# A change to a kernel

A Trainium2 kernel in Tile. Each change is traced through the code before it is run; then its result is given, and at the end why.

## The inputs

From the reference program:

~~~python
D_MODEL = 1024
BATCH = 1
SEQ = 1024
DEPTH = 2
CHUNK = 64
N_META = 16
N_MIXERS = 2
N_FOX = (DEPTH + 1) // 2
N_RWKV = DEPTH // 2
D_INNER = D_MODEL
FOX_HEAD_DIM = 64
FOX_HEADS = D_INNER // FOX_HEAD_DIM
Q_BLOCK = 128
FOX_IN = 4 * D_INNER + FOX_HEADS
RWKV_HEAD = 64
RWKV_HEADS = D_INNER // RWKV_HEAD
LORA_W = 64
LORA_A = 64
RWKV_IN = 4 * D_INNER + LORA_W + LORA_A
NORM_EPS = 1e-6
GN_EPS = 64e-5
DECAY_SCALE = math.exp(-0.5)
kernel_name = 'fox_rwkv7_meta_hybrid'
_drawn_inputs = setup_inputs
def setup_inputs(seed: int = 0) -> dict:
    key = jax.random.key(seed)
    ks = jax.random.split(key, 20)
    f32 = jnp.float32
    D = D_MODEL
    nrm = lambda kk, shape, s: jax.random.normal(kk, shape, f32) * s
    return {
        'x': nrm(ks[0], (BATCH, SEQ, D), 1.0),
        'meta_tokens': nrm(ks[1], (N_META, D), 1.0),
        'norm_pre': 1.0 + nrm(ks[2], (DEPTH, D), 0.02),
        'norm_post': 1.0 + nrm(ks[3], (DEPTH, D), 0.02),
        'fox_w_in': nrm(ks[4], (N_FOX, D, FOX_IN), D ** -0.5),
        'fox_b_f': jax.random.uniform(ks[5], (N_FOX, FOX_HEADS), f32, 1.0, 5.0),
        'fox_w_out': nrm(ks[6], (N_FOX, D_INNER, D), D_INNER ** -0.5),
        'rwkv_w_in': nrm(ks[7], (N_RWKV, D, RWKV_IN), D ** -0.5),
        'rwkv_mu': jax.random.uniform(ks[8], (N_RWKV, RWKV_IN), f32, 0.0, 1.0),
        'rwkv_w0': -0.5 + nrm(ks[9], (N_RWKV, D_INNER), 0.5),
        'rwkv_w_up': nrm(ks[10], (N_RWKV, LORA_W, D_INNER), 0.5 * LORA_W ** -0.5),
        'rwkv_a0': nrm(ks[11], (N_RWKV, D_INNER), 0.1),
        'rwkv_a_up': nrm(ks[12], (N_RWKV, LORA_A, D_INNER), 0.5 * LORA_A ** -0.5),
        'rwkv_k_k': 0.85 + nrm(ks[13], (N_RWKV, D_INNER), 0.05),
        'rwkv_k_a': 1.0 + nrm(ks[14], (N_RWKV, D_INNER), 0.05),
        'rwkv_r_k': nrm(ks[15], (N_RWKV, RWKV_HEADS, RWKV_HEAD), 0.1),
        'rwkv_ln_w': 1.0 + nrm(ks[16], (N_RWKV, D_INNER), 0.02),
        'rwkv_ln_b': nrm(ks[17], (N_RWKV, D_INNER), 0.02),
        'rwkv_w_out': nrm(ks[18], (N_RWKV, D_INNER, D), D_INNER ** -0.5),
    }
def setup_inputs(seed=0):
    import zlib
    import numpy as np
    out = dict(_drawn_inputs(seed))
    spreads = {}
    factors = {}
    for name, (base, spread) in spreads.items():
        noise = np.random.default_rng([zlib.crc32(name.encode()), seed]).standard_normal(out[name].shape)
        drawn = base * np.exp(spread * noise) if base else spread * noise
        out[name] = __import__('jax').numpy.asarray(drawn.astype(out[name].dtype))
    for name, factor in factors.items():
        out[name] = (out[name] * factor).astype(out[name].dtype)
    return out
~~~

## The kernel

This version passes the check below. Parts that the changes do not touch are left out, as marked.

~~~python
import math
from contextlib import ExitStack
import concourse.bass as bass
import concourse.tile as tile
from concourse import mybir
from concourse._compat import with_exitstack
from concourse.masks import make_identity
F32 = mybir.dt.float32
F32R = mybir.dt.float32r
AF = mybir.ActivationFunctionType
ALU = mybir.AluOpType
AX = mybir.AxisListType
PSUM = bass.MemoryType.PSUM
P = 128
D = 1024
KT = D // P
META = 16
SEQ = 1024
L = SEQ + META
NT = (L + P - 1) // P
LP = NT * P
NH = 16
HD = 64
NP = NH // 2
NORM_EPS = 1e-6
GN_EPS = 64e-5
DECAY = math.exp(-0.5)
NEG = -1.0e30
FCH = ((0, 384), (384, 384), (768, 272))
HV = ((0, 528, 48, ((0, 5), (5, 4))), (528, 512, 0, ((0, 4), (4, 4))))
MB = 5
MC = 9
LAG = 2
QCH = ((0, 256), (256, 256), (512, 256), (768, 272))
def drive(*streams):
    live = [[g, float(total), 0.0] for g, total in streams if g is not None]
    while live:
        live.sort(key=lambda s: s[2] / s[1])
        s = live[0]
        try:
            next(s[0])
            s[2] += 1
        except StopIteration:
            live.pop(0)
def seq(*gens):
    for g in gens:
        yield from g
def run(*gens):
    for _ in seq(*gens):
        pass
@with_exitstack
def fox_rwkv_kernel(
# ... lines 53 to 56 left out
    rwkv_k_a, rwkv_r_k, rwkv_ln_w, rwkv_ln_b, rwkv_w_out,
    out, dbg=None,
):
    nc = tc.nc
    pe, act, dve, pool, sp = nc.tensor, nc.scalar, nc.vector, nc.gpsimd, nc.sync
    dram = ctx.enter_context(tc.tile_pool(name="dram", bufs=1, space=bass.MemoryType.DRAM))
    h1_dram = dram.tile([L, D], F32, tag="h1", name="h1")
    zf_dram = dram.tile([NP, P, L], F32, tag="zf", name="zf")
    zr_dram = dram.tile([NP, P, SEQ], F32, tag="zr", name="zr")
    const = ctx.enter_context(tc.tile_pool(name="const", bufs=1, reuse_waits="tile"))
    ident = const.tile([P, P], F32, tag="ident", name="ident")
    make_identity(nc, ident)
    act.preload_act_table_set("natural_log_exp_and_others")
    eps_t = const.tile([P, 1], F32, tag="eps", name="eps")
    pool.memset(eps_t, NORM_EPS)
    ones = const.tile([P, P], F32, tag="ones", name="ones")
    pool.memset(ones, 1.0)
    zeros = const.tile([P, P], F32, tag="zeros", name="zeros")
    pool.memset(zeros, 0.0)
    wp = ctx.enter_context(tc.tile_pool(name="w", bufs=2, reuse_waits="tile"))
    def tok(i):
        return min(P, L - i * P)
    def rstd_of(pool_, ss, n, tag):
        r = pool_.tile([P, 1], F32, tag=tag, name=tag)
        act.activation(r[:n], ss[:n], AF.Ln, bias=eps_t[:n], scale=1.0 / D)
        act.activation(r[:n], r[:n], AF.Exp, scale=-0.5)
        return r
    def u_tile(tiles, banks, small, h, n, gB, parts):
        sq, un = tiles
        ss = small.tile([P, 1], F32, tag="ss", name="ss")
# ... lines 87 to 89 left out
        for half in range(2):
            pt = banks[half]()
            for j in range(4):
                k = half * 4 + j
                pe.transpose(pt[:, j, :n], un[:n, k * P : (k + 1) * P], ident[:n, :n])
            ks = slice(half * 4, half * 4 + 4)
            for a, b, dst in parts:
                hi, lo = dst(0, ks), dst(1, ks)
                act.activation(hi, pt[:, :, a:b], AF.Copy)
                dve.tensor_tensor(out=lo, in0=pt[:, :, a:b], in1=hi.bitcast(F32), op=ALU.subtract)
    def bcast_row(row_ap):
        return row_ap.partition_broadcast(P)
    def load_w(w_in, col, name):
        hi = wp.tile([P, KT, P], F32R, tag="whi", name="whi")
        lo = wp.tile([P, KT, P], F32R, tag="wlo", name="wlo")
        wv = w_in[0, :, col : col + P].rearrange("(k p) f -> p k f", p=P)
        for k0 in range(0, KT, 4):
            ks = slice(k0, k0 + 4)
            raw = wp.tile([P, 4, P], F32, tag="wraw", name="wraw")
            sp.dma_start(raw, wv[:, ks, :])
            act.activation(hi[:, ks, :], raw, AF.Copy)
            pool.tensor_tensor(out=lo[:, ks, :], in0=raw, in1=hi[:, ks, :].bitcast(F32), op=ALU.subtract)
        return hi, lo
    def proj_chunk(ps, w, u, cols, width):
        hi, lo = w
        n = 0
        for a, b in ((hi, u[0]), (hi, u[1]), (lo, u[0])):
            for k in range(KT):
                pe.matmul(ps[:, :width], a[:, k, :], b[:, k, cols : cols + width], start=n == 0, stop=n == 3 * KT - 1)
                n += 1
                if n % 6 == 0:
                    yield
    fx = ExitStack()
    fps = ctx.enter_context(ExitStack())
    pj = fps.enter_context(tc.tile_pool(name="fpj", bufs=2, space=PSUM, reuse_waits="tile"))
    pst = fps.enter_context(tc.tile_pool(name="fst", bufs=2, space=PSUM, reuse_waits="tile"))
    pmx = fps.enter_context(tc.tile_pool(name="fmx", bufs=1, space=PSUM, reuse_waits="tile"))
    pmisc = fps.enter_context(tc.tile_pool(name="fms", bufs=1, space=PSUM, reuse_waits="tile"))
    up = fx.enter_context(tc.tile_pool(name="u", bufs=1, reuse_waits="tile"))
    fset = fx.enter_context(tc.tile_pool(name="fset", bufs=1, reuse_waits="tile"))
    vp = fx.enter_context(tc.tile_pool(name="fv", bufs=3, reuse_waits="tile"))
    ep = fx.enter_context(tc.tile_pool(name="fe", bufs=LAG + 1, reuse_waits="tile"))
    sp2 = fx.enter_context(tc.tile_pool(name="fs", bufs=2, reuse_waits="tile"))
    uF = [up.tile([P, KT, L], F32R, tag=f"u{n}", name=f"u{n}") for n in ("hi", "lo")]
    NS = 4
    QX, QY, KX, KY = [None] * NS, [None] * NS, [None] * NS, [None] * NS
    def set_tile(nm, s, dt=F32R):
        return fset.tile([P, LP], dt, tag=f"{nm}{s}", name=f"{nm}{s}")
    rows2 = fset.tile([P, 1], F32, tag="rows2", name="rows2")
    pool.affine_select(out=rows2, in_=ones[:, 0:1], pattern=[[0, 1]], compare_op=ALU.is_ge, fill=0.0,
                       base=-66, channel_multiplier=1)
    cmask = fset.tile([P, P], F32, tag="cmask", name="cmask")
    pool.affine_select(out=cmask, in_=zeros, pattern=[[-1, P]], compare_op=ALU.is_ge, fill=NEG,
                       base=0, channel_multiplier=1)
    def head_set(s):
        QX[s], QY[s], KX[s], KY[s] = (set_tile(nm, s) for nm in ("qx", "qy", "kx", "ky"))
        act.activation(QX[s][64:68, :], ones[64:68, 0:1].to_broadcast([4, LP]), AF.Copy)
        dve.tensor_copy(KX[s][64:68, :], rows2[64:68, :].to_broadcast([4, LP]))
        dve.tensor_copy(QX[s][0:64, L:LP], zeros[0:64, : LP - L])
        dve.tensor_copy(KX[s][0:64, L:LP], zeros[0:64, : LP - L])
        dve.tensor_copy(KY[s][:, L:LP], zeros[:, : LP - L])
    gB = set_tile("ky", 3, F32)[:, :D]
    act.dma_start(gB, bcast_row(norm_pre[0]))
    for i in range(NT):
        n = tok(i)
        h = set_tile(("qx", "qy", "kx")[i % 3], 2, F32)[:, :D]
        if i == 0:
            sp.dma_start(h[:META], meta_tokens)
            sp.dma_start(h[META:P], x[0, 0 : P - META])
        else:
            sp.dma_start(h[:n], x[0, i * P - META : i * P - META + n])
        banks = (lambda: pst.tile([P, 4, P], F32, tag="st", name="tp"),
                 lambda: pmisc.tile([P, 4, P], F32, tag="pv", name="tp", bufs=2))
        tiles = (set_tile("ky", 2, F32)[:, :D], set_tile(("qx", "qy")[i % 2], 3, F32)[:, :D])
        u_tile(tiles, banks, sp2, h, n, gB, [(0, n, lambda q, ks, c=slice(i * P, i * P + n): uF[q][:, ks, c])])
    bf = fset.tile([NH, 1], F32, tag="bf", name="bf")
    act.dma_start(bf, fox_b_f[0].rearrange("(p o) -> p o", o=1))
    cb_dram = dram.tile([NH, 2, L], F32, tag="cb", name="cb")
    w = (wp.tile([P, KT, P], F32R, tag="whi", name="whi"), wp.tile([P, KT, P], F32R, tag="wlo", name="wlo"))
    wv = fox_w_in[0, :, 4 * D : 4 * D + NH].rearrange("(k p) f -> p k f", p=P)
    for k0 in range(0, KT, 4):
        ks = slice(k0, k0 + 4)
        raw = wp.tile([P, 4, P], F32, tag="wraw", name="wraw")
        pool.memset(raw, 0.0)
        sp.dma_start(raw[:, :, :NH], wv[:, ks, :])
        act.activation(w[0][:, ks, :], raw, AF.Copy)
        pool.tensor_tensor(out=w[1][:, ks, :], in0=raw, in1=w[0][:, ks, :].bitcast(F32), op=ALU.subtract)
    xb = vp.tile([P, NT, P], F32R, tag="vv", name="xb").rearrange("p a b -> p (a b)").bitcast(F32)[:NH, :L]
    for c0, cw in FCH:
        ps = pj.tile([P, 512], F32, tag="pj", name="pj")
        run(proj_chunk(ps, w, uF, c0, cw))
        dve.tensor_scalar(out=xb[:, c0 : c0 + cw], in0=ps[:NH, :cw], scalar1=bf, scalar2=None, op0=ALU.add)
    e = sp2.tile([P, L], F32, tag="zb", name="lf")[:NH, :]
    dve.scalar_tensor_tensor(out=e, in0=xb, scalar=-1.0, in1=xb, op0=ALU.mult, op1=ALU.min)
    act.activation(e, e, AF.Exp)
    act.activation(e, e, AF.Ln, bias=1.0)
    dve.tensor_scalar(out=xb, in0=xb, scalar1=0.0, scalar2=None, op0=ALU.min)
    dve.tensor_tensor(out=e, in0=e, in1=xb, op=ALU.subtract)
    one_r = sp2.tile([P, L], F32, tag="zb", name="one_r")[:NH, :]
    dve.memset(one_r, 1.0)
    dve.tensor_tensor_scan(out=xb, data0=one_r, data1=e, initial=0.0, op0=ALU.mult, op1=ALU.add)
    cbs = [vp.tile([P, NT, P], F32R, tag="vv", name="cb").rearrange("p a b -> p (a b)")[:NH, :L] for _ in range(2)]
    dve.tensor_copy(cbs[0], xb)
    dve.tensor_tensor(out=cbs[1], in0=xb, in1=cbs[0].bitcast(F32), op=ALU.subtract)
    for r in range(2):
        sp.dma_start(cb_dram[:, r, :], cbs[r].bitcast(F32))
    VV, ZB = {}, {}
    def proj_v(p):
        w = load_w(fox_w_in, 2 * D + p * P, "v")
        for hh in range(2):
            VV[2 * p + hh] = vp.tile([P, NT, P], F32R, tag="vv", name="vv")
        for c0, cw in FCH:
            ps = pj.tile([P, 512], F32, tag="pj", name="pj")
            yield from proj_chunk(ps, w, uF, c0, cw)
            vt = sp2.tile([P, 3 * P], F32, tag="vt", name="vt")
            if cw < 3 * P:
                pool.memset(vt[:, cw:], 0.0)
            act.activation(vt[:, :cw], ps[:, :cw], AF.Copy)
            pt = pj.tile([P, 4, P], F32, tag="pj", name="vtp")
            for j in range(3):
                pe.transpose(pt[:, j, :], vt[:, j * P : (j + 1) * P], ident)
            gs = slice(c0 // P, c0 // P + 3)
            for hh in range(2):
                vv = VV[2 * p + hh]
                src = pt[:, :3, hh * HD : (hh + 1) * HD]
                hi, lo = vv[:, gs, hh * HD : (hh + 1) * HD], vv[:, gs, HD - hh * HD : P - hh * HD]
                act.activation(hi, src, AF.Copy)
                dve.tensor_tensor(out=lo, in0=src, in1=hi.bitcast(F32), op=ALU.subtract)
    def proj_g(p):
        w = load_w(fox_w_in, 3 * D + p * P, "g")
        for c0, cw in FCH:
            ps = pj.tile([P, 512], F32, tag="pj", name="pj")
            yield from proj_chunk(ps, w, uF, c0, cw)
            s = sp2.tile([P, 3 * P], F32, tag="sg", name="sg")[:, :cw]
            act.activation(s, ps[:, :cw], AF.Exp, scale=-1.0)
            act.activation(s, s, AF.Ln, bias=1.0)
            act.activation(s, s, AF.Exp, scale=-1.0)
            dve.tensor_tensor(out=s, in0=ps[:, :cw], in1=s, op=ALU.mult)
            pool.tensor_tensor(out=s, in0=s, in1=ZB[p][:, c0 : c0 + cw], op=ALU.mult)
            sp.dma_start(zf_dram[p, :, c0 : c0 + cw], s)
    def proj_k(p):
        sets = [(2 * p + hh) % NS for hh in range(2)]
        w = load_w(fox_w_in, D + p * P, "k")
        for c0, cw in FCH:
            ps = pj.tile([P, 512], F32, tag="pj", name="pj")
            yield from proj_chunk(ps, w, uF, c0, cw)
            c = slice(c0, c0 + cw)
            for hh, s in enumerate(sets):
                src = ps[hh * HD : (hh + 1) * HD, :cw]
                act.activation(KX[s][0:64, c], src, AF.Copy)
                act.activation(KY[s][64:128, c], src, AF.Copy)
                dve.tensor_tensor(out=KY[s][0:64, c], in0=src, in1=KX[s][0:64, c].bitcast(F32), op=ALU.subtract)
        for hh, s in enumerate(sets):
            sp.dma_start(KX[s][64:66, :L].bitcast(F32), cb_dram[2 * p + hh])
    def proj_q(p):
        sets = [(2 * p + hh) % NS for hh in range(2)]
        w = load_w(fox_w_in, p * P, "q")
        for c0, cw in FCH:
            ps = pj.tile([P, 512], F32, tag="pj", name="pj")
            yield from proj_chunk(ps, w, uF, c0, cw)
            c = slice(c0, c0 + cw)
            for hh, s in enumerate(sets):
                src = ps[hh * HD : (hh + 1) * HD, :cw]
                act.activation(QX[s][0:64, c], src, AF.Copy, scale=0.125)
                act.activation(QY[s][0:64, c], src, AF.Copy, scale=0.125)
                dve.scalar_tensor_tensor(out=QY[s][64:128, c], in0=src, scalar=0.125,
                                         in1=QX[s][0:64, c].bitcast(F32), op0=ALU.mult, op1=ALU.subtract)
    def head_max(h):
        s = h % NS
        qx, kx = QX[s], KX[s]
        off = sp2.tile([P, 3, NT], F32, tag="off", name="off")
        mx = sp2.tile([P, NT], F32, tag="mx", name="mx")
        junk = sp2.tile([P, P], F32, tag="jk", name="jk")
        for qt in range(NT):
            wd = min(L, (qt + 1) * P)
            d0 = qt * P
            lhs = qx[0:66, d0 : d0 + P]
            for j, n0 in enumerate(range(0, wd, 512)):
                n1 = min(wd, n0 + 512)
                ps = pmx.tile([P, 512], F32, tag="mx", name="psmx")
                pe.matmul(ps[:, : n1 - n0], lhs, kx[0:66, n0:n1], start=True, stop=True)
                o1 = min(n1, d0) - n0
                if o1:
                    dve.tensor_reduce(out=off[:, j, qt : qt + 1], in_=ps[:, :o1], axis=AX.X, op=ALU.max)
                if n1 > d0:
                    dw = wd - d0
                    dve.tensor_tensor_reduce(out=junk[:, :dw], in0=ps[:, o1 : o1 + dw], in1=cmask[:, :dw], scale=1.0,
                                             scalar=off[:, j, qt : qt + 1] if o1 else -3.0e38,
                                             op0=ALU.add, op1=ALU.max, accum_out=mx[:, qt : qt + 1])
                yield
        dve.tensor_tensor(out=mx[:, 4:], in0=mx[:, 4:], in1=off[:, 0, 4:], op=ALU.max)
        dve.tensor_tensor(out=mx[:, 8:], in0=mx[:, 8:], in1=off[:, 1, 8:], op=ALU.max)
        pt = pmx.tile([P, 512], F32, tag="mx", name="pmt")
        pe.transpose(pt[:NT, :P], mx, ident)
        mr = sp2.tile([NT, 2, P], F32R, tag="mr", name="mr")
        act.activation(mr[:, 0, :], pt[:NT, :P], AF.Copy, scale=-1.0)
        dve.scalar_tensor_tensor(out=mr[:, 1, :], in0=pt[:NT, :P], scalar=-1.0, in1=mr[:, 0, :].bitcast(F32),
                                 op0=ALU.mult, op1=ALU.subtract)
        for r in range(2):
            sp.dma_start(qx[66 + r : 67 + r, :].bitcast(F32), mr[:, r, :].bitcast(F32))
    def head_main(h):
        s = h % NS
        p, hh = divmod(h, 2)
        qx, qy, kx, ky = QX[s], QY[s], KX[s], KY[s]
        if hh == 0:
            ZB[p] = sp2.tile([P, L], F32, tag="zb", name="zb")
        r0 = hh * HD
        rs = slice(r0, r0 + HD)
        os_ = slice(HD - r0, P - r0)
        def scores(c, kt):
            q0, qw = c["q0"], c["qw"]
            kn = min(P, L - kt * P)
            o = max(0, kt * P - q0)
            w = qw - o
            cs = slice(q0 + o, q0 + qw)
            ks = slice(kt * P, kt * P + P)
            ps = pst.tile([P, 512], F32, tag="st", name="st")
            pe.matmul(ps[:, :w], ky[:, ks], qy[:, cs], start=True, stop=False)
            pe.matmul(ps[:, :w], kx[0:68, ks], qx[0:68, cs], start=False, stop=True)
            if kt == 0:
                c["acc"] = sp2.tile([P, 272], F32, tag="acc", name="acc")
            acc = c["acc"]
            ex = ep.tile([P, 272], F32, tag="ex", name="ex") if kt else acc
            eh = ep.tile([P, 272], F32R, tag="eh", name="eh")
            el = ep.tile([P, 272], F32R, tag="el", name="el")
            act.activation(ex[:kn, :w], ps[:kn, :w], AF.Exp)
            if kt * P < q0:
                act.activation(eh[:kn, :w], ex[:kn, :w], AF.Copy)
            else:
                dw = min(P, w)
                pool.affine_select(out=ex[:kn, :dw], in_=ex[:kn, :dw], pattern=[[1, dw]],
                                   compare_op=ALU.is_ge, fill=0.0, base=0, channel_multiplier=-1)
                dve.tensor_copy(eh[:kn, :w], ex[:kn, :w])
            dve.tensor_tensor(out=el[:kn, :w], in0=ex[:kn, :w], in1=eh[:kn, :w].bitcast(F32), op=ALU.subtract)
            if kt:
                pool.tensor_tensor(out=acc[:kn, o:qw], in0=acc[:kn, o:qw], in1=ex[:kn, :w], op=ALU.add)
            return eh, el, kn, o, w
        def values(c, kt, eh, el, kn, o, w):
            q0, qw, nk = c["q0"], c["qw"], c["nk"]
            if kt == 0:
                c["po"] = pmisc.tile([P, 512], F32, tag="pv", name="pv", bufs=2)
            po = c["po"]
            for n, e in enumerate((eh, el)):
                pe.matmul(po[:, o:qw], VV[h][:kn, kt, :], e[:kn, :w],
                          start=kt == 0 and n == 0, stop=kt == nk - 1 and n == 1)
        def finish(c):
            q0, qw, po = c["q0"], c["qw"], c["po"]
            pl = pmisc.tile([P, 512], F32, tag="ms", name="ms")
            pe.matmul(pl[:, :qw], ones, c["acc"][:, :qw], start=True, stop=True)
            rl = sp2.tile([P, 272], F32, tag="rl", name="rl")
            act.activation(rl[rs, :qw], pl[rs, :qw], AF.Ln)
            act.activation(rl[rs, :qw], rl[rs, :qw], AF.Exp, scale=-1.0)
            ol = sp2.tile([P, 272], F32, tag="ol", name="ol")
            act.activation(ol[rs, :qw], po[os_, :qw], AF.Copy)
            dve.tensor_tensor(out=ol[rs, :qw], in0=po[rs, :qw], in1=ol[rs, :qw], op=ALU.add)
            dve.tensor_tensor(out=ZB[p][rs, q0 : q0 + qw], in0=ol[rs, :qw], in1=rl[rs, :qw], op=ALU.mult)
        late = []
        for q0, qw in QCH:
            c = dict(q0=q0, qw=qw, nk=min(NT, (q0 + qw + P - 1) // P))
            for kt in range(c["nk"]):
                r = scores(c, kt)
                late.append(lambda c=c, kt=kt, r=r: values(c, kt, *r))
                if kt == c["nk"] - 1:
                    late[-1] = lambda c=c, kt=kt, r=r: (values(c, kt, *r), finish(c))
                if len(late) > LAG:
                    late.pop(0)()
                yield
        for f in late:
            f()
# ... lines 359 to 361 left out
    MAIN, MAX, PROJ = 21, 14, 12
    drive((head_max(0), MAX), (proj_v(0), PROJ))
    head_set(2)
    head_set(3)
    for p in range(NP):
        last = p == NP - 1
        a = (seq(proj_k(p + 1), proj_q(p + 1)), 2 * PROJ) if not last else (proj_g(p - 1), PROJ)
        drive((head_main(2 * p), MAIN), (head_max(2 * p + 1), MAX), a)
        if last:
            drive((head_main(2 * p + 1), MAIN), (proj_g(p), PROJ))
        else:
            b = (seq(proj_v(p + 1), proj_g(p - 1)), 2 * PROJ) if p else (proj_v(p + 1), PROJ)
            drive((head_main(2 * p + 1), MAIN), (head_max(2 * p + 2), MAX), b)
    fx.close()
    upool = ctx.enter_context(tc.tile_pool(name="ur", bufs=1, side="right", reuse_waits="tile"))
    UW = HV[0][1] + 2
    uR = [upool.tile([P, KT, UW], F32R, tag=f"r{n}", name=f"r{n}") for n in ("hi", "lo")]
    T1 = HV[1][0] - 1
    u2_dram = dram.tile([2, P, KT, L - T1], F32, tag="u2", name="u2")
    for t in uR:
        dve.tensor_copy(t[:, :, 0:1], zeros[:, :KT].rearrange("p (k o) -> p k o", o=1))
    def load_wo(wo, raw_of, src):
        whi = wo.tile([P, KT, D], F32R, tag="whi", name="wohi")
        wlo = wo.tile([P, KT, D], F32R, tag="wlo", name="wolo")
        for k in range(KT):
            raw = raw_of()
            sp.dma_start(raw, src[k * P : (k + 1) * P, :])
            act.activation(whi[:, k, :], raw, AF.Copy)
            dve.tensor_tensor(out=wlo[:, k, :], in0=raw, in1=whi[:, k, :].bitcast(F32), op=ALU.subtract)
        return whi, wlo
    def out_proj(halves, zhi, zlo, whi, wlo):
        for half, ps in enumerate(halves):
            cs = slice(half * 512, half * 512 + 512)
            m = 0
            for a, b in ((zhi, whi), (zhi, wlo), (zlo, whi)):
                for k in range(KT):
                    pe.matmul(ps, a[:, k, :], b[:, k, cs], start=m == 0, stop=m == 3 * KT - 1)
                    m += 1
    def post_norm(small, halves, jk, h, n, gpost):
        ss = small.tile([P, 2], F32, tag="ss2", name="ss2")
        for half, ps in enumerate(halves):
            act.activation(jk[:n, :512], ps[:n], AF.Square, accum_out=ss[:n, half : half + 1])
        dve.tensor_tensor(out=ss[:n, 0:1], in0=ss[:n, 0:1], in1=ss[:n, 1:2], op=ALU.add)
        r = rstd_of(small, ss[:, 0:1], n, "rstd2")
        for half, ps in enumerate(halves):
            cs = slice(half * 512, half * 512 + 512)
            dve.scalar_tensor_tensor(out=jk[:n, cs], in0=ps[:n], scalar=r[:n], in1=gpost[:n, cs], op0=ALU.mult, op1=ALU.mult)
        pool.tensor_tensor(out=h[:n], in0=h[:n], in1=jk[:n], op=ALU.add)
    with ExitStack() as fo:
        wo = fo.enter_context(tc.tile_pool(name="wo", bufs=1, reuse_waits="tile"))
        t2 = fo.enter_context(tc.tile_pool(name="t2", bufs=2, reuse_waits="tile"))
        whi, wlo = load_wo(wo, lambda: t2.tile([P, D], F32, tag="wor", name="wor"), fox_w_out[0])
        gpost = wo.tile([P, D], F32, tag="gpost", name="gpost")
        act.dma_start(gpost, bcast_row(norm_post[0]))
        gpre = wo.tile([P, D], F32, tag="gpre", name="gpre")
        act.dma_start(gpre, bcast_row(norm_pre[1]))
        for i in range(NT):
            n = tok(i)
            z = t2.tile([P, KT, P], F32, tag="z2", name="z2")
            if n < P:
                pool.memset(z, 0.0)
            sp.dma_start(z[:, :, :n], zf_dram[:, :, i * P : i * P + n].rearrange("k p t -> p k t"))
            h = t2.tile([P, D], F32, tag="h2", name="h2")
            if i == 0:
                sp.dma_start(h[:META], meta_tokens)
                sp.dma_start(h[META:P], x[0, 0 : P - META])
            else:
                sp.dma_start(h[:n], x[0, i * P - META : i * P - META + n])
            zhi = t2.tile([P, KT, P], F32R, tag="zhi", name="zhi")
            zlo = t2.tile([P, KT, P], F32R, tag="zlo", name="zlo")
            act.activation(zhi, z, AF.Copy)
            dve.tensor_tensor(out=zlo, in0=z, in1=zhi.bitcast(F32), op=ALU.subtract)
            if i % 2:
                halves = [pmisc.tile([P, 512], F32, tag="pv", name="pm", bufs=2) for _ in range(2)]
            else:
                halves = [pj.tile([P, 512], F32, tag="pj", name="pm") for _ in range(2)]
            out_proj(halves, zhi, zlo, whi, wlo)
            jk = t2.tile([P, D], F32, tag="junk", name="junk")
            post_norm(t2, halves, jk, h, n, gpost)
            sp.dma_start(h1_dram[i * P : i * P + n, :], h[:n])
            t0, t1 = i * P, i * P + n
            parts = []
            if t0 <= HV[0][1]:
                e = min(t1, HV[0][1] + 1)
                parts.append((0, e - t0, lambda q, ks, c=slice(t0 + 1, e + 1): uR[q][:, ks, c]))
            if t1 > T1:
                f = max(t0, T1)
                us = [t2.tile([P, KT, P], F32R, tag=f"us{q}", name=f"us{q}") for q in range(2)]
                parts.append((f - t0, n, lambda q, ks, us=us, w=t1 - f: us[q][:, ks, :w]))
            banks = [lambda: pst.tile([P, 4, P], F32, tag="st", name="tp")] * 2
            u_tile((jk, t2.tile([P, D], F32, tag="un", name="un")), banks, t2, h, n, gpre, parts)
            if t1 > T1:
                for q in range(2):
                    sp.dma_start(u2_dram[q, :, :, f - T1 : t1 - T1], us[q][:, :, : t1 - f].bitcast(F32))
    fps.close()
    drp = ctx.enter_context(tc.tile_pool(name="drp", bufs=2, space=bass.MemoryType.DRAM))
    with ExitStack() as rx:
        rc = rx.enter_context(tc.tile_pool(name="rc", bufs=1, reuse_waits="tile"))
        r1 = rx.enter_context(tc.tile_pool(name="r1", bufs=1, reuse_waits="tile"))
        r2 = rx.enter_context(tc.tile_pool(name="r2", bufs=2, reuse_waits="tile"))
        rb = rx.enter_context(tc.tile_pool(name="rb", bufs=6, reuse_waits="tile"))
        rr = rx.enter_context(tc.tile_pool(name="rr", bufs=3, reuse_waits="tile"))
        pj = rx.enter_context(tc.tile_pool(name="rpj", bufs=2, space=PSUM, reuse_waits="tile"))
        psc = rx.enter_context(tc.tile_pool(name="rsc", bufs=1, space=PSUM, reuse_waits="tile"))
        pch = rx.enter_context(tc.tile_pool(name="rch", bufs=1, space=PSUM, reuse_waits="tile"))
        A, B = slice(0, 64), slice(64, 128)
        hsl = (A, B)
        vrow = r1.tile([P, 256], F32, tag="pr", name="vrow")[:, :P]
        off = {}
        n = 0
        for nm, t, cnt in (("mu", rwkv_mu, 33), ("w0", rwkv_w0, 8), ("a0", rwkv_a0, 8), ("kk", rwkv_k_k, 8),
                           ("ka", rwkv_k_a, 8), ("rk", rwkv_r_k, 8), ("lw", rwkv_ln_w, 8), ("lb", rwkv_ln_b, 8)):
            src = t[0] if nm != "rk" else t[0].rearrange("h d -> (h d)")
            act.dma_start(vrow[n : n + cnt, :], src.rearrange("(t p) -> t p", p=P))
            off[nm] = n
            n += cnt
        pv = psc.tile([P, 512], F32, tag="sc0", name="sc0")
        pe.transpose(pv[:, :n], vrow[:n, :], ident[:n, :n])
        vec = rc.tile([P, n], F32, tag="vec", name="vec")
        dve.tensor_copy(vec, pv[:, :n])
        omu = rc.tile([P, 33], F32, tag="omu", name="omu")
        dve.tensor_scalar(out=vec[:, 24:32], in0=vec[:, 24:32], scalar1=0.5, scalar2=None, op0=ALU.mult)
        dve.tensor_scalar(out=omu, in0=vec[:, 0:33], scalar1=-1.0, scalar2=1.0, op0=ALU.mult, op1=ALU.add)
        dve.tensor_scalar(out=omu[:, 24:32], in0=vec[:, 24:32], scalar1=-1.0, scalar2=0.5, op0=ALU.mult, op1=ALU.add)
        for nm in ("w0", "a0", "ka"):
            o = off[nm]
            dve.tensor_scalar(out=vec[:, o : o + 8], in0=vec[:, o : o + 8], scalar1=0.5, scalar2=None, op0=ALU.mult)
        oka = rc.tile([P, 8], F32, tag="oka", name="oka")
        dve.tensor_scalar(out=oka, in0=vec[:, off["ka"] : off["ka"] + 8], scalar1=-1.0, scalar2=1.0, op0=ALU.mult, op1=ALU.add)
        def col(nm, p):
            return vec[:, off[nm] + p : off[nm] + p + 1]
        m_le = rc.tile([P, HD], F32, tag="mle", name="mle")
        m_lt = rc.tile([P, HD], F32, tag="mlt", name="mlt")
        bsum = rc.tile([P, P], F32, tag="bsum", name="bsum")
        cent = rc.tile([P, P], F32, tag="cent", name="cent")
        pool.memset(bsum, 0.0)
        for hs in hsl:
            pool.memset(bsum[hs, hs], 1.0)
            for m, bs in ((m_le, 0), (m_lt, -1)):
                pool.affine_select(out=m[hs], in_=ones[hs, :HD], pattern=[[1, HD]], compare_op=ALU.is_ge, fill=0.0,
                                   base=bs, channel_multiplier=-1)
        dve.scalar_tensor_tensor(out=cent, in0=bsum, scalar=-1.0 / HD, in1=ident, op0=ALU.mult, op1=ALU.add)
        bs2 = rc.tile([P, 2], F32, tag="bs2", name="bs2")
        dve.tensor_copy(bs2[:, 0:1], bsum[:, 0:1])
        dve.tensor_copy(bs2[:, 1:2], bsum[:, HD : HD + 1])
        nhalf = rc.tile([P, 8], F32, tag="nhalf", name="nhalf")
        pool.memset(nhalf, -0.5)
        rst = rc.tile([P, MB, HD], F32, tag="rst", name="rst")
        pool.memset(rst, 1.0)
        pool.memset(rst[:, :, 0:1], 0.0)
        ML = MC * HD
        TW = rc.tile([P, ML], F32R, tag="TW", name="TW")
        TA = rc.tile([P, ML], F32R, tag="TA", name="TA")
        rS = rc.tile([P, 2, ML], F32, tag="rS", name="rS")
        vSs = [rc.tile([P, 2, ML], F32, tag=f"vS{n}", name=f"vS{n}") for n in range(2)]
        Es = [rc.tile([P, 2, ML], F32, tag=f"E{n}", name=f"E{n}") for n in range(2)]
        G = rc.tile([P, 2, ML], F32, tag="G", name="G")
        LTs = [rc.tile([P, 4 * MC, HD], F32, tag=f"LT{n}", name=f"LT{n}") for n in range(2)]
        for t in LTs:
            pool.memset(t[32:64, :, 0:32], 0.0)
        Sst = rc.tile([P, NP, HD], F32, tag="Sst", name="Sst")
        pool.memset(Sst, 0.0)
        def span(v, b):
            t0, n, pad, blocks = HV[v]
            c0, m = blocks[b]
            lo = pad if b == 0 else 0
            return c0 * HD, m * HD, lo, c0 * HD + lo - pad
        def mix(v, b, ps, j, dst):
            _, bw, lo, _ = span(v, b)
            nt = bw - lo
            tmp = r2.tile([P, MB * HD], F32, tag="mt", name="mt")
            act.activation(tmp[:, :nt], ps[:, 0:nt], AF.Identity, scale=vec[:, j : j + 1])
            dve.scalar_tensor_tensor(out=dst, in0=ps[:, 1 : nt + 1], scalar=omu[:, j : j + 1], in1=tmp[:, :nt],
                                     op0=ALU.mult, op1=ALU.add)
        def r_proj(v, b, w):
            _, bw, lo, u0 = span(v, b)
            ps = pj.tile([P, 512], F32, tag="pj", name="pj")
            run(proj_chunk(ps, w, uR, u0, bw - lo + 2))
            return ps
        def r_lora(v):
# ... lines 542 to 545 left out
            for b in range(2):
# ... lines 547 to 549 left out
                lw = r2.tile([P, MB * HD], F32, tag="ks", name="ks")
                mix(v, b, ps, 32, lw[:, :nt])
                th = r2.tile([P, MB * HD], F32, tag="tw", name="tw")
# ... lines 553 to 558 left out
        def r_stage1(s):
# ... lines 560 to 562 left out
            s["gam"] = r2.tile([P, 2, MC], F32, tag="gam", name="gam")
            s["ssd"] = drp.tile([4, MC * HD], F32, tag="ssd", name="ssd")
            pad = HV[v][2]
            for i in range(2):
# ... lines 567 to 576 left out
                for nm, t in (("wu", rwkv_w_up), ("au", rwkv_a_up)):
                    raw = r1.tile([P, P], F32, tag="luraw", name="luraw")
                    for hs in hsl:
                        sp.dma_start(raw[hs, :], t[0, :, p * P : (p + 1) * P])
                    hi = r1.tile([P, P], F32R, tag=nm + "h", name=nm + "h")
                    lo_ = r1.tile([P, P], F32R, tag=nm + "l", name=nm + "l")
# ... lines 583 to 591 left out
        def r_kblock(s, i, p, b, ps, lws):
# ... lines 593 to 597 left out
            F = lambda t: t.rearrange("p c t -> p (c t)")[:, :bw]
            kS = r2.tile([P, MB, HD], F32, tag="ks", name="ks")
# ... lines 600 to 603 left out
            for nm, (hi, lo_), T, half in (("tw", lws[0], TW, A), ("ta", lws[1], TA, B)):
                ps = psc.tile([P, 512], F32, tag="sc0" if half is A else "sc1", name="sc0")
                pe.matmul(ps[:, :bw], hi, T[:, cs], start=True, stop=False)
                pe.matmul(ps[:, :bw], lo_[half], T[half, cs], start=False, stop=True)
                t = r2.tile([P, MB, HD], F32, tag=nm, name=nm)
# ... lines 609 to 612 left out
            gi = r1.tile([P, MB, HD], F32, tag="gi", name="gi")
            dve.tensor_tensor_scan(out=F(gi), data0=F(rst), data1=F(thw), initial=0.0, op0=ALU.mult, op1=ALU.add)
            g65 = r1.tile([P, MB, HD + 1], F32, tag="g65", name="g65")
# ... lines 616 to 619 left out
            kk = r1.tile([P, MB, HD], F32, tag="kk", name="kk")
            dve.tensor_scalar(out=F(kk), in0=F(kS), scalar1=col("kk", p), scalar2=None, op0=ALU.mult)
            act.activation(F(thw), F(kk), AF.Square)
            ps = psc.tile([P, 512], F32, tag="sc0", name="sc0")
            pe.matmul(ps[:2, :bw], bs2, F(thw), start=True, stop=True)
            ssr = r1.tile([2, MB * HD], F32, tag="ssr", name="ssr")
            act.activation(ssr[:, :bw], ps[:2, :bw], AF.Copy)
            act.dma_start(s["ssd"][2 * i : 2 * i + 2, cs], ssr[:, :bw])
            AR = rb.tile([P, MB, 3, HD], F32, tag="AR", name="AR")
            PQ = rb.tile([P, MB, 2, HD], F32, tag="PQ", name="PQ")
            BK = rb.tile([P, MB, 2, HD], F32, tag="BK", name="BK")
# ... lines 631 to 636 left out
            kf = r1.tile([P, MB, HD], F32, tag="kf", name="kf")
# ... lines 638 to 644 left out
            ps = psc.tile([P, 512], F32, tag="sc1", name="sc1")
            pe.matmul(ps[:, :bw], bsum, rS[:, i, cs], start=True, stop=True)
            E = s["E"][:, i, cs]
            dve.tensor_tensor(out=E, in0=ps[:, :bw], in1=s["vS"][:, i, cs], op=ALU.mult)
            pool.tensor_scalar(out=E, in0=E, scalar1=col("lb", p), scalar2=None, op0=ALU.add)
            for j0 in range(0, nck, 4):
                m = min(4, nck - j0)
                js = slice(j0, j0 + m)
                pss = [psc.tile([P, 4, 2, HD], F32, tag=f"sc{hh}", name=f"sc{hh}") for hh in range(2)]
# ... lines 654 to 664 left out
        def r_invert(s):
            nu = 4 * s["nck"]
            NU = 2 * nu
            LT = s["LT"]
            ltd = drp.tile([64, 4 * MC, HD], F32, tag="ltd", name="ltd")
            act.dma_start(ltd[:, :nu, :], LT[64:128, :nu, :])
            lu = r1.tile([P, 4 * MC, 32], F32, tag="lu", name="lu")[:NU, :32, :]
            g = r1.tile([P, 32], F32, tag="g", name="g")[:NU]
# ... lines 673 to 682 left out
            tu = r1.tile([P, 32, 32], F32, tag="tu", name="tu")[:NU]
            pr = r1.tile([P, 256], F32, tag="pr", name="pr")[:NU]
# ... lines 685 to 694 left out
            ttd = drp.tile([8 * MC, 32, 32], F32, tag="ttd", name="ttd")
# ... lines 696 to 700 left out
            tg = r1.tile([P, 4 * MC, 32], F32, tag="lu", name="tg")
# ... lines 702 to 704 left out
            for u0 in range(0, nu, 16):
                m = min(16, nu - u0)
                ps = pch.tile([P, 16, 32], F32, tag=f"ch{n % 2}", name=f"mg{n % 2}")
# ... lines 708 to 711 left out
            for u0 in range(0, nu, 16):
                m = min(16, nu - u0)
                ps = pch.tile([P, 16, 32], F32, tag=f"ch{n % 2}", name=f"mg{n % 2}")
# ... lines 715 to 718 left out
        def r_stage2(s):
            v, q = s["v"], s["q"]
            for i in range(2):
                p = 2 * q + i
                w = load_w(rwkv_w_in, 3 * D + p * P, "g")
                for b in range(2):
# ... lines 725 to 728 left out
                    th = r2.tile([P, MB * HD], F32, tag="mt", name="mt")
# ... lines 730 to 732 left out
        def r_prep(s, i, c):
            m = min(2, s["nck"] - c)
            t = rr.tile([P, 2, 4, HD], F32, tag="rhs", name="rhs")
            w3 = rr.tile([P, 2, 2, HD], F32, tag="w3", name="w3")
            pv = pch.tile([P, 8, HD], F32, tag="vt", name="vt")
# ... lines 738 to 747 left out
        def r_scan(s):
# ... lines 749 to 757 left out
            for c in range(nck):
                e = c % 2
                lastc = c == nck - 1
                if not (v == 0 and c == 0) and y0 is None:
                    y0 = c
                    Y = pch.tile([P, 2, 4, HD], F32, tag="Y", name="Y")
                for i in range(2):
# ... lines 765 to 767 left out
                    S = (t[A, 3, :], t[B, 2, :])
                    ps = pch.tile([P, 8, HD], F32, tag=f"ch{i}", name=f"ch{i}")
                    zs = r1.tile([64, 2, HD], F32, tag=f"zs{i}", name=f"zs{i}")
# ... lines 771 to 778 left out
                    if not (lastc and v == 1):
                        sg = r1.tile([P, HD], F32, tag=f"Sg{i}", name=f"Sg{i}")
# ... lines 781 to 801 left out
        def r_fin(s, c0, Y):
            y = r2.tile([P, 2, 4, HD], F32, tag="y", name="y")
            act.activation(y, Y, AF.Copy)
            var = r2.tile([P, 8], F32, tag="va", name="va")
            yv = y.rearrange("p i c d -> p (i c) d")
            z = [r1.tile([P, 4, HD], F32, tag=f"z{i}", name=f"z{i}") for i in range(2)]
# ... lines 808 to 816 left out
            for i in range(2):
                p = 2 * s["q"] + i
                pt = pch.tile([P, 4, 2, HD], F32, tag="vt", name="vt")
# ... lines 820 to 846 left out
    with ExitStack() as ro:
        wo = ro.enter_context(tc.tile_pool(name="rwo", bufs=1, reuse_waits="tile"))
        wr = ro.enter_context(tc.tile_pool(name="rwr", bufs=2, reuse_waits="tile"))
        t2 = ro.enter_context(tc.tile_pool(name="rt2", bufs=2, reuse_waits="tile"))
        pm = ro.enter_context(tc.tile_pool(name="rpm", bufs=2, space=PSUM, reuse_waits="tile"))
        act.preload_act_table_set("natural_log_exp_and_others")
        whi = wo.tile([P, KT, D], F32R, tag="whi", name="wohi")
        wlo = wo.tile([P, KT, D], F32R, tag="wlo", name="wolo")
        for k in range(KT):
            raw = wr.tile([P, D], F32, tag="wor", name="wor")
# ... lines 857 to 859 left out
        gpost = wo.tile([P, D], F32, tag="gpost", name="gpost")
        act.dma_start(gpost, bcast_row(norm_post[1]))
        for i in range(SEQ // P):
            z = t2.tile([P, KT, P], F32, tag="z2", name="z2")
            sp.dma_start(z, zr_dram[:, :, i * P : (i + 1) * P].rearrange("k p t -> p k t"))
            h = t2.tile([P, D], F32, tag="h2", name="h2")
            sp.dma_start(h, h1_dram[META + i * P : META + (i + 1) * P, :])
            zhi = t2.tile([P, KT, P], F32R, tag="zhi", name="zhi")
            zlo = t2.tile([P, KT, P], F32R, tag="zlo", name="zlo")
            act.activation(zhi, z, AF.Copy)
            dve.tensor_tensor(out=zlo, in0=z, in1=zhi.bitcast(F32), op=ALU.subtract)
            ps = pm.tile([P, D], F32, tag="pm", name="pm")
# ... lines 872 to 878 left out
            jk = t2.tile([P, D], F32, tag="junk", name="junk")
            ss = t2.tile([P, 1], F32, tag="ss", name="ss")
# ... lines 881 to 885 left out
_INS = ['x', 'meta_tokens', 'norm_pre', 'norm_post', 'fox_w_in', 'fox_b_f', 'fox_w_out', 'rwkv_w_in', 'rwkv_mu',
        'rwkv_w0', 'rwkv_w_up', 'rwkv_a0', 'rwkv_a_up', 'rwkv_k_k', 'rwkv_k_a', 'rwkv_r_k', 'rwkv_ln_w',
        'rwkv_ln_b', 'rwkv_w_out']
_OUTS = [((1, 1024, 1024), 'float32')]
def kernel(**inputs):
# ... lines 891 to 897 left out
    for name in _INS:
        a = _np.ascontiguousarray(inputs[name])
        arrays[f"in_{name}_dram"] = a
        args.append(nc.dram_tensor(f"in_{name}_dram", a.shape, _mybir.dt.from_np(a.dtype), kind="ExternalInput").ap())
    for i, (shape, dtype) in enumerate(_OUTS):
        dt = _mybir.dt.from_np(_np.dtype(dtype))
        args.append(nc.dram_tensor(f"out_{i}_dram", shape, dt, kind="ExternalOutput").ap())
# ... lines 905 to 910 left out
~~~

## The check

Each version is built for the chip and then run in the instruction-level simulator with its race detector on. The run must end, and the outputs must be finite and agree with the reference within bounds. A version can fail by a data race, a semaphore race, a deadlock, NaN or inf, wrong values, a read of memory that it has not written, or a refusal by the build. The simulator fills memory that was never written with NaN and refuses most reads of bytes that still belong to an earlier tile. Tile gives a tile its slot at its first write; tiles of one tag take their slots in the order in which the code first writes them, while other ready work may be reordered; a deadlock over slots is found when the kernel is built.

## Change 1, to the kernel above

~~~diff
--- before.py
+++ after.py
@@ -117,7 +117,7 @@
             for k in range(KT):
                 pe.matmul(ps[:, :width], a[:, k, :], b[:, k, cols : cols + width], start=n == 0, stop=n == 3 * KT - 1)
                 n += 1
-                if n % 6 == 0:
+                if n % 3 == 0:
                     yield
     fx = ExitStack()
     fps = ctx.enter_context(ExitStack())
@@ -198,23 +198,31 @@
         w = load_w(fox_w_in, 2 * D + p * P, "v")
         for hh in range(2):
             VV[2 * p + hh] = vp.tile([P, NT, P], F32R, tag="vv", name="vv")
+        pend = []
         for c0, cw in FCH:
             ps = pj.tile([P, 512], F32, tag="pj", name="pj")
-            yield from proj_chunk(ps, w, uF, c0, cw)
+            for n, _ in enumerate(proj_chunk(ps, w, uF, c0, cw)):
+                if n == 1 and pend:
+                    pend.pop(0)()
+                yield
             vt = sp2.tile([P, 3 * P], F32, tag="vt", name="vt")
             if cw < 3 * P:
                 pool.memset(vt[:, cw:], 0.0)
             act.activation(vt[:, :cw], ps[:, :cw], AF.Copy)
-            pt = pj.tile([P, 4, P], F32, tag="pj", name="vtp")
-            for j in range(3):
-                pe.transpose(pt[:, j, :], vt[:, j * P : (j + 1) * P], ident)
-            gs = slice(c0 // P, c0 // P + 3)
-            for hh in range(2):
-                vv = VV[2 * p + hh]
-                src = pt[:, :3, hh * HD : (hh + 1) * HD]
-                hi, lo = vv[:, gs, hh * HD : (hh + 1) * HD], vv[:, gs, HD - hh * HD : P - hh * HD]
-                act.activation(hi, src, AF.Copy)
-                dve.tensor_tensor(out=lo, in0=src, in1=hi.bitcast(F32), op=ALU.subtract)
+            def turn(vt=vt, c0=c0):
+                pt = pj.tile([P, 4, P], F32, tag="pj", name="vtp")
+                for j in range(3):
+                    pe.transpose(pt[:, j, :], vt[:, j * P : (j + 1) * P], ident)
+                gs = slice(c0 // P, c0 // P + 3)
+                for hh in range(2):
+                    vv = VV[2 * p + hh]
+                    src = pt[:, :3, hh * HD : (hh + 1) * HD]
+                    hi, lo = vv[:, gs, hh * HD : (hh + 1) * HD], vv[:, gs, HD - hh * HD : P - hh * HD]
+                    act.activation(hi, src, AF.Copy)
+                    dve.tensor_tensor(out=lo, in0=src, in1=hi.bitcast(F32), op=ALU.subtract)
+            pend.append(turn)
+        yield
+        pend.pop(0)()
     def proj_g(p):
         w = load_w(fox_w_in, 3 * D + p * P, "g")
         for c0, cw in FCH:
@@ -279,6 +287,7 @@
                 yield
         dve.tensor_tensor(out=mx[:, 4:], in0=mx[:, 4:], in1=off[:, 0, 4:], op=ALU.max)
         dve.tensor_tensor(out=mx[:, 8:], in0=mx[:, 8:], in1=off[:, 1, 8:], op=ALU.max)
+        yield
         pt = pmx.tile([P, 512], F32, tag="mx", name="pmt")
         pe.transpose(pt[:NT, :P], mx, ident)
         mr = sp2.tile([NT, 2, P], F32R, tag="mr", name="mr")
@@ -343,23 +352,30 @@
             act.activation(ol[rs, :qw], po[os_, :qw], AF.Copy)
             dve.tensor_tensor(out=ol[rs, :qw], in0=po[rs, :qw], in1=ol[rs, :qw], op=ALU.add)
             dve.tensor_tensor(out=ZB[p][rs, q0 : q0 + qw], in0=ol[rs, :qw], in1=rl[rs, :qw], op=ALU.mult)
-        late = []
+        late, ends, done = [], [], []
+        def advance():
+            if ends and len(done) >= ends[0][0]:
+                finish(ends.pop(0)[1])
+            if late:
+                late.pop(0)()
+            done.append(0)
         for q0, qw in QCH:
             c = dict(q0=q0, qw=qw, nk=min(NT, (q0 + qw + P - 1) // P))
             for kt in range(c["nk"]):
                 r = scores(c, kt)
                 late.append(lambda c=c, kt=kt, r=r: values(c, kt, *r))
                 if kt == c["nk"] - 1:
-                    late[-1] = lambda c=c, kt=kt, r=r: (values(c, kt, *r), finish(c))
+                    ends.append((len(done) + len(late) + 1, c))
                 if len(late) > LAG:
-                    late.pop(0)()
+                    advance()
                 yield
-        for f in late:
-            f()
+        while late or ends:
+            advance()
+            yield
     head_set(0)
     head_set(1)
     run(proj_k(0), proj_q(0))
-    MAIN, MAX, PROJ = 21, 14, 12
+    MAIN, MAX, PROJ = 21 + LAG, 15, 72 // 3
     drive((head_max(0), MAX), (proj_v(0), PROJ))
     head_set(2)
     head_set(3)
~~~

### Trace

1. Hunks in diff order.
   - `proj_chunk`: yields every 3 matmuls instead of 6.
   - `proj_v`: the transposes and the hi/lo split move into `turn`, called at yield index 1 of the next chunk. Touches PSUM tag `pj` (2 slots), `vt` (2) and `vv` (3).
   - `head_max`: one extra `yield` before `pmt`, tag `mx`.
   - `head_main`: `finish` leaves the last `late` entry and is queued in `ends`. Touches `pv` (2), `ms` (1), `acc` (2), `rl`, `ol` and the writes into `ZB[p]`.
   - Weights: MAIN 21→23, MAX 14→15, PROJ 12→24.

2. `proj_chunk`. Three operand pairs times KT=8 give 24 matmuls, so there are 8 yields per chunk and 24 per projection, which matches `72 // 3`. The tail code after a chunk runs on the next() that follows its eighth yield. For chunk 0 that is the generator's ninth next().

3. `proj_v`, slots. First-write order on `pj` is ps0, ps1, pt0, ps2, pt1, pt2. Can pt0 lack a slot while ps1 is open? ps0's last reader is `act.activation(vt[:, :cw], ps[:, :cw], AF.Copy)`, emitted before ps1 begins, so pt0 takes ps0's bank. ps2 comes after ps1's copy into vt1, which frees a bank. pt1 then follows the readers of pt0. pt0 and ps1 sit in different banks, so the transposes leave the open accumulation alone; the Trainium skill's PSUM page limits the clear of written bits to the bank that holds the output. No cycle appears.

4. `proj_v`, closures. `turn(vt=vt, c0=c0)` binds both values per chunk, and `p` is fixed for the generator. `pend` after chunk 0 holds turn0, popped at n==1 of chunk 1; turn1 goes in chunk 2, and the trailing pop takes turn2. At most two `vt` tiles are alive: vt1 is written after turn0 has been emitted. Every column group of VV is therefore written before the drive returns, and `head_main(2p+2)` reads VV only in a later drive.

5. `head_max`. Yields by hand: qt 0–3 give one each, qt 4–7 two each, qt 8 (wd=1040) three, so 15, and 16 with the new one. Only one `head_max` is live in a drive, so nothing else takes `mx` across the pause. The DMAs into qx rows 66 and 67 still come before StopIteration, hence before that head's `head_main`. MAX=15 is only a ratio divisor.

6. `head_main`, numbering. The nk values are 2, 4, 6, 9, so global steps are chunk 0: 0–1, chunk 1: 2–5, chunk 2: 6–11, chunk 3: 12–20. At step t (t≥2), `advance` runs values(t-2). The `ends` entry is `len(done) + len(late) + 1`. For chunk 0 at t=1 that is 0+2+1=3; for chunk 1 at t=5, 3+3+1=7; for chunk 2 at t=11, 9+3+1=13; for chunk 3 at t=20, 18+3+1=22. `advance` at step t starts with len(done)=t-2, so finish(0) is at t=5, finish(1) at t=9, finish(2) at t=15. In the drain, values 19 and 20 bring done to 21, an empty advance brings 22, and the next one runs finish(3). Total yields are 25.

7. `head_main`, slots. Does delayed `finish` starve `acc`? Chunk 2's acc is first written at t=6, and finish(0), the last reader of chunk 0's acc, is emitted at t=5. Chunk 3's acc at t=12 follows finish(1) at t=9. For `pv`: chunk 2's po is first written by values(6) at t=8, after finish(0); chunk 3's by values(12) at t=14, after finish(1). `eh`/`el` keep three live tiles, as `ep` has LAG+1=3. All these orders hold.

8. `ZB[p]` readers. `finish` is the only printed writer: `dve.tensor_tensor(out=ZB[p][rs, q0 : q0 + qw], ...)`. The reader is `pool.tensor_tensor(out=s, in0=s, in1=ZB[p][:, c0 : c0 + cw], op=ALU.mult)` in `proj_g`. For 0<p<7 and in the first drive of p=7, the call is `proj_g(p - 1)`, whose ZB is complete. The last drive differs: `drive((head_main(2 * p + 1), MAIN), (proj_g(p), PROJ))` runs head 15 beside the reader of ZB[7]. Head 15 writes rows 64:128 of the same tile. Is each read still emitted after its writes?

9. Old schedule for that drive. The tail of chunk 0 was proj_g's fifth next(), taken at ratio 4/12. Main moved from 6/21 to 7/21, which ties with 4/12; the stable sort kept main first, so the eighth main next() (t=7, values(5) and finish(1)) came before the read of columns 0:384. At the end, the tie 21/21 against 12/12 let main drain first. The old order held.

10. New schedule, chunk 0. The read is in proj_g's ninth next(), taken at count 8, ratio 8/24=0.333. With main at 7 (7/23=0.304), proj at 7/24=0.292 goes first and reaches 8. Main at 0.304 is then smaller and goes to 8 (8/23=0.348). Proj at 0.333 is picked next and emits its tail. Main has emitted steps t=0..7, so finish(0) is in but finish(1), at t=9, is two next() calls away. The read covers partitions 0:128 and columns 0:384. Rows 64:128, columns 256:384 of ZB[7] have no write yet, because chunk 1 owns columns 256:512.

11. Could dependency tracking repair this? The dependency is taken from the order in which accesses are written in the code. The read now precedes the write, so the later DVE write would wait for the Pool read instead. The bytes of that `zb` slot (bufs=2) last belonged to ZB[5], and nothing in ZB[7]'s lifetime has filled them.

12. Remaining chunks. Columns 384:768 are read at count 16, ratio 0.667; main has 16 next() calls by then, so finish(2) at t=15 is in. Columns 768:1040 are read at count 24, ratio 1.0. Main is then at 23 or 24, while finish(3) needs its 25th next(), so rows 64:128 of 768:1040 are also read too early.

13. Weighing. Slot order, closures and PSUM use hold. The last drive's read of ZB[7] before finish(1) follows from fixed arithmetic on every build, and it is met before the second early read at columns 768:1040. The forecast is a refused read of bytes that ZB[7] never wrote and that still belong to an earlier `zb` tile.

Verdict before the run: it reads memory that it has not written, or goes out of bounds (chance of passing: 3 in 100).

### Result

The version read memory that it had not written, or went out of bounds.

~~~text
RuntimeError: Attempt to read data for sbuf tensor zb_8831 (id: 1325) accessed memory that's potentially conflicting with
  - zb_6525 (line 304, id: 975)
~~~

## Trying a fix

Steps 10 and 11 found this: `zb_8831` is likely ZB[7], read by `proj_g(7)` before head 15's finish(1), and `zb_6525` the slot's earlier tile. A repair must hold each ZB read until both heads have written its columns, which also covers step 12's second read.

~~~diff
--- before.py
+++ after.py
@@ -194,5 +194,5 @@
     for r in range(2):
         sp.dma_start(cb_dram[:, r, :], cbs[r].bitcast(F32))
-    VV, ZB = {}, {}
+    VV, ZB, ZE = {}, {}, {}
     def proj_v(p):
         w = load_w(fox_w_in, 2 * D + p * P, "v")
@@ -234,4 +234,6 @@
             act.activation(s, s, AF.Exp, scale=-1.0)
             dve.tensor_tensor(out=s, in0=ps[:, :cw], in1=s, op=ALU.mult)
+            while min(ZE.get(2 * p, 0), ZE.get(2 * p + 1, 0)) < c0 + cw:
+                yield
             pool.tensor_tensor(out=s, in0=s, in1=ZB[p][:, c0 : c0 + cw], op=ALU.mult)
             sp.dma_start(zf_dram[p, :, c0 : c0 + cw], s)
@@ -353,4 +355,5 @@
             dve.tensor_tensor(out=ol[rs, :qw], in0=po[rs, :qw], in1=ol[rs, :qw], op=ALU.add)
             dve.tensor_tensor(out=ZB[p][rs, q0 : q0 + qw], in0=ol[rs, :qw], in1=rl[rs, :qw], op=ALU.mult)
+            ZE[h] = q0 + qw
         late, ends, done = [], [], []
         def advance():
~~~

Each `finish` records its end column, so reads ending at 384, 768 and 1040 wait for ends 512, 768 and 1040 of both heads. Each waiting yield raises the projection's ratio, so `drive` returns to head 15 and the loop ends. In earlier drives both records are already 1040. The pause holds only one `pj` bank and one `sg` tile, neither used by `head_main`. The remaining risk is a fault hidden behind the first. Chance of passing: 93 in 100.

The patched version passed the check.

The pass confirms that holding each `ZB[p]` read back until both heads have recorded its columns removes the refused read; the patched version was not run on a chip. It is a cure: the program's own order of write and read changes. In the last drive `proj_g(7)` emits no further chunk while it waits. The new weights and the delayed `finish` stay. No run tested the change's other hunks alone. The try's list of what the pause holds is wrong: the last reader of the `pj` tile is emitted before the wait, while the projection's `whi` and `wlo` tiles stay in use until its last chunk; `head_main` uses none of these.

## Why change 1 failed

The deciding rule is the check's: most reads of bytes that still belong to an earlier tile are refused, this one among them. Before the change, only the order of calls in `drive` protected the read. The tie 4/12 = 7/21 left main first, and `finish` of columns 256:512 rode on step 7. On a chip, by the code, the early read comes first in program order, so stale values would reach `zf_dram`: harm, not run.

The trace in hindsight. Step 10 decided it, and its count holds. Step 2 is false for one stream: "24 per projection" is 25 for `proj_v`, which gained a `yield` before its last pop; nothing follows from that. Step 12 left "23 or 24" open; the order gives 23, since 23/24 lets proj reach 24/24 ahead of main in the list. Its second early read, columns 768:1040, is in the failing version by the same arithmetic. The message names no columns; in program order the read of columns 0:384 comes first. The patched version lacks it, because the wait before the last chunk's read lasts until `ZE[15]` is 1040. Step 11 holds by the tracking rule it states: ordering by code position does not rescue a read emitted before its write.

To carry over. When a change moves a read or a write within a generator, changes how often a generator yields, or alters the weights of `drive`, recount the call at which each read of a tile shared with another generator in the same drive is emitted, and compare it with the call that emits the write.
